# A change to a kernel

A Trainium2 kernel in Tile for eight cores. Each change is traced through the code before it is run; then its result is given, and at the end why.

## The inputs

From the reference program:

~~~python
D_MODEL = 1024
BATCH = 1
SEQ = 1024
DEPTH = 1
MIX_WIDTH = D_MODEL
RET_HEADS = 4
RET_DK = MIX_WIDTH // (2 * RET_HEADS)
RET_DV = MIX_WIDTH // (2 * RET_HEADS)
RET_WIDTH = RET_HEADS * RET_DV
RET_CHUNK = 128
DIFF_HEADS = 4
DIFF_DQK = MIX_WIDTH // (4 * DIFF_HEADS)
DIFF_DV = 2 * DIFF_DQK
DIFF_WIDTH = DIFF_HEADS * DIFF_DV
Q_BLOCK = 128
IN_SPLITS = [RET_HEADS * RET_DK, RET_HEADS * RET_DK, RET_WIDTH, RET_WIDTH,
             DIFF_HEADS * 2 * DIFF_DQK, DIFF_HEADS * 2 * DIFF_DQK, DIFF_WIDTH]
IN_COLS = sum(IN_SPLITS)
IN_OFFSETS = [int(o) for o in np.cumsum(IN_SPLITS)[:-1]]
PEER_HEADS = 8
PEER_TOPK = 16
N_KEYS = 128
N_EXPERTS = N_KEYS * N_KEYS
PEER_DQ = 256
PEER_TOKEN_BLOCK = 128
RMS_EPS = 1e-6
NEG_INF = -1e30
kernel_name = "hybrid_retnet_diffattn_peer"
_drawn_inputs = setup_float32
def setup_float32(seed: int = 0) -> dict:
    key = jax.random.key(0)
    ks = jax.random.split(key, 13)
    f = jnp.float32
    x = jax.random.normal(ks[0], (BATCH, SEQ, D_MODEL), f)
    norm_mix_g = 1.0 + 0.02 * jax.random.normal(ks[1], (DEPTH, D_MODEL), f)
    w_in = jax.random.normal(ks[2], (DEPTH, D_MODEL, IN_COLS), f) * D_MODEL ** -0.5
    diff_lambda = 0.1 * jax.random.normal(ks[3], (DEPTH, 4, DIFF_DQK), f)
    diff_subln_g = 1.0 + 0.02 * jax.random.normal(ks[4], (DEPTH, DIFF_DV), f)
    w_out = jax.random.normal(ks[5], (DEPTH, MIX_WIDTH, D_MODEL), f) * MIX_WIDTH ** -0.5
    norm_ffn_g = 1.0 + 0.02 * jax.random.normal(ks[6], (DEPTH, D_MODEL), f)
    peer_wq = jax.random.normal(ks[7], (DEPTH, D_MODEL, PEER_HEADS * PEER_DQ), f) * D_MODEL ** -0.5
    peer_subkeys = jax.random.normal(ks[8], (DEPTH, PEER_HEADS, 2, N_KEYS, PEER_DQ // 2), f) * (PEER_DQ // 2) ** -0.5
    peer_u = jax.random.normal(ks[9], (DEPTH, N_EXPERTS, D_MODEL), f) * D_MODEL ** -0.5
    peer_v = jax.random.normal(ks[10], (DEPTH, N_EXPERTS, D_MODEL), f) * PEER_TOPK ** -0.5
    final_norm_g = 1.0 + 0.02 * jax.random.normal(ks[11], (D_MODEL,), f)
    return {"x": x, "norm_mix_g": norm_mix_g, "w_in": w_in, "diff_lambda": diff_lambda,
            "diff_subln_g": diff_subln_g, "w_out": w_out, "norm_ffn_g": norm_ffn_g,
            "peer_wq": peer_wq, "peer_subkeys": peer_subkeys, "peer_u": peer_u,
            "peer_v": peer_v, "final_norm_g": final_norm_g}
def setup_float32(seed=0):
    import zlib
    import numpy as np
    out = dict(_drawn_inputs(seed))
    spreads = {}
    factors = {'diff_lambda': 7.069, 'diff_subln_g': 4.006, 'norm_ffn_g': 9.808, 'final_norm_g': 8.041}
    for name, (base, spread) in spreads.items():
        noise = np.random.default_rng([zlib.crc32(name.encode()), seed]).standard_normal(out[name].shape)
        drawn = base * np.exp(spread * noise) if base else spread * noise
        out[name] = __import__('jax').numpy.asarray(drawn.astype(out[name].dtype))
    for name, factor in factors.items():
        out[name] = (out[name] * factor).astype(out[name].dtype)
    return out
def setup_inputs():
    return {k: jnp.asarray(v).astype(jnp.bfloat16) for k, v in setup_float32(0).items()}
~~~

## The kernel

This version passes the check below. Parts that the changes do not touch are left out, as marked.

~~~python
from contextlib import ExitStack
import numpy as np
import ml_dtypes
import concourse.bass as bass
import concourse.tile as tile
from concourse import mybir
from concourse.replica_groups import get_hbm_peer
F32 = mybir.dt.float32
F16 = mybir.dt.float16
BF = mybir.dt.bfloat16
U16 = mybir.dt.uint16
OP = mybir.AluOpType
AF = mybir.ActivationFunctionType
AX = mybir.AxisListType
# ... lines 15 to 21 left out
def _tables():
    r = np.arange(128)
    m = np.arange(128)
    dmask = np.zeros((8, 128, 2, 4, 128), np.float64)
# ... lines 26 to 28 left out
    for c in range(8):
# ... lines 30 to 34 left out
        for u in range(2):
            for d in range(4):
                dist = 256 * d + qoff[None, :] - koff[u][:, None]
                dmask[c, :, u, 3 - d, :] = np.where(dist >= 0, np.exp(lg * np.maximum(dist, 0)), 0.0) * 128.0 ** -0.5
            causal[c, :, u, :] = np.where(qoff[:, None] >= koff[u][None, :], 0.0, -1e30)
            causT[c, :, u, :] = causal[c, :, u, :].T
# ... lines 41 to 45 left out
    return dict(
        dmask=dmask.astype(np.float16),
# ... lines 48 to 53 left out
        ones=np.ones((128, 128), np.float16),
        idf=np.eye(128).astype(np.float16),
        idb=np.eye(128).astype(ml_dtypes.bfloat16),
# ... lines 57 to 59 left out
def kernel(tc, ins, outs):
    nc = tc.nc
    tab = {k: nc.inline_tensor(np.ascontiguousarray(v), name="tab_" + k) for k, v in _tables().items()}
    x, w_in, w_out, wq = ins["x"], ins["w_in"], ins["w_out"], ins["peer_wq"]
    out = outs[0]
    ET = mybir.EngineType
    spid = nc.sync.snap(nc.sync.partition_id())
    spar = nc.sync.snap(spid % 2)
    shead = nc.sync.snap(spid // 2)
    V, S, G, T = nc.vector, nc.scalar, nc.gpsimd, nc.tensor
    K = 1024
# ... lines 71 to 75 left out
    with ExitStack() as es:
        cst = es.enter_context(tc.sbuf_pool(name="cst", bufs=1))
        big = es.enter_context(tc.sbuf_pool(name="big", bufs=1))
        sm = es.enter_context(tc.sbuf_pool(name="sm", bufs=3))
        ph = ExitStack()
        pools = [ph.enter_context(tc.psum_pool(name="psA1", bufs=3)), ph.enter_context(tc.psum_pool(name="psB1", bufs=2))]
        def bt(shape, dt, off, name):
            return big.tile(shape, dt, offset=int(off), name=name)
        def pa(shape, dt, name):
            return pools[0].tile(shape, dt, name=name, tag="a")
        def pb(shape, dt, name):
            return pools[1].tile(shape, dt, name=name, tag="b")
        idf = cst.tile([128, 128], F16, name="idf")
        idb = cst.tile([128, 128], BF, name="idb")
        gmix = cst.tile([128, 8], BF, name="gmix")
        gffn = cst.tile([128, 8], BF, name="gffn")
        xt = [bt([128, 2, 1024], BF, (96 + 4 * q) * K, f"x{q}") for q in range(2)]
        xv = x[0].rearrange("(i e two r) d -> e two r i d", e=2, two=2, r=64)
        def load_x(hf):
            for e in range(2):
                nc.sync.dma_start(
                    out=xt[hf][64 * e:64 * e + 64, :, :],
                    in_=xv[e, bass.ds(spar, 1), :, 2 * hf:2 * hf + 2, :].rearrange("o r i d -> (o r) i d"))
        win = {s: bt([128, 8, 128], BF, (112 + 2 * z) * K, f"win{s}") for z, s in enumerate((1, 5, 0, 4))}
        wvg = bt([128, 8, 3, 128], BF, 120 * K, "wvg")
        wv = w_in[0].rearrange("(k p) (s h c) -> s p k h c", p=128, s=7, h=4)
        wdst = {s: win[s][:] for s in (1, 5, 0, 4)}
        for z, s in enumerate((2, 6, 3)):
# ... lines 104 to 121 stand in the diff
        qB = bt([128, 512], F16, 134 * K, "qB")
        for t in kA + [qA]:
            G.memset(t[64:128, :], 0.0)
        for t in kB + [qB]:
            G.memset(t[0:64, :], 0.0)
        G.memset(qA[64:65, :], 1.0)
        G.memset(qB[0:1, :], 1.0)
        for u in range(2):
            G.memset(kA[u][96:97, :], 1.0)
            G.memset(kB[u][32:33, :], 1.0)
        negh = cst.tile([128, 16], F32, name="negh")
        G.memset(negh[:], -0.5)
        vv = [bt([128, 4, 2, 130], F16, 138 * K + 2304 * u, f"vv{u}") for u in range(2)]
        G.memset(vv[0][:, :, :, 128:130], 1.0)
        nmw = [[bt([128, 128], F16, 183 * K + 1024 + 256 * (4 * z + i), f"nmw{z}{i}") for i in range(4)] for z in range(2)]
        for z in range(2):
            for i in range(4):
                G.memset(nmw[z][i][:], 0.0)
        for u in range(2):
            kpsrc = tab["kpos"][bass.ds(spid, 1), u, :, :].rearrange("o p j -> (o p) j")
            nc.sync.dma_start(out=kA[u][64:65, :], in_=kpsrc)
# ... lines 143 to 155 stand in the diff
            G.tensor_tensor(out=dst, in0=dst, in1=negh[0:n, 0:dst.shape[1]], op=OP.pow)
        ss4 = cst.tile([128, 4], F32, name="ss4")
        rs4 = cst.tile([128, 4], F32, name="rs4")
        rs4h = cst.tile([128, 4], F32, name="rs4h")
        xT = bt([128, 8, 512], F16, 145 * K, "xT")
        rB = bt([128, 512], F32, 165 * K, "rB")
        wz = bt([128, 512], BF, 155 * K, "wz")
        V.memset(wz[:], 0.0)
        def warm(n):
            ps = pa([128, 512], F32, "warm")
            for _ in range(n):
                T.matmul(ps[:], wz[:, 0:128], wz[:], start=True, stop=True)
        def xpose(hf):
            for z in range(2):
                ps = (pb if hf == 0 else pa)([128, 4, 2, 128], BF, f"pt{hf}{z}")
                for k in range(4):
                    for j in range(2):
# ... lines 173 to 180 stand in the diff
        def norm_sq(js):
# ... lines 182 to 188 stand in the diff
        def norms():
            V.tensor_scalar(out=rs4[:], in0=ss4[:], scalar1=1.0 / 1024, scalar2=1e-6, op0=OP.mult, op1=OP.add)
# ... lines 191 to 218 stand in the diff
        def proj_vg(b):
            ps = pb([128, 384], F32, "pp")
            for kt in range(8):
                T.matmul(ps[:], xT[:, kt, b * 128:(b + 1) * 128], wvg[:, kt, :, :].rearrange("p s c -> p (s c)"), start=kt == 0, stop=kt == 7)
            vlast = S.activation(out=vv[0][:, b, :, 0:128], in_=ps[:, 0:256].rearrange("p (s c) -> p s c", s=2), func=AF.Copy, scale=rs4[:, b:b + 1])
            th = sm.tile([128, 128], F32, name="th", bufs=2)
            rg = sm.tile([128, 128], F32, name="rg", bufs=2)
            S.activation(out=th[:], in_=ps[:, 256:384], func=AF.Tanh, scale=rs4h[:, b:b + 1])
            V.tensor_scalar(out=rg[:], in0=ps[:, 256:384], scalar1=rs4[:, b:b + 1], scalar2=None, op0=OP.mult)
            V.scalar_tensor_tensor(out=sil[:, b, :], in0=th[:], scalar=1.0, in1=rg[:], op0=OP.add, op1=OP.mult)
            return vlast
        ysend = bt([128, 8, 2, 64], F16, 161 * K, "ysend")
        yrecv = bt([128, 2, 8, 64], F16, 163 * K, "yrecv")
        nlam = cst.tile([128, 1], F32, name="nlam")
        gsf = cst.tile([128, 128], F32, name="gsf")
        PT, smk = {}, {}
        halves = ((qA, kA, 96), (qB, kB, 32))
        def blk(i):
            return slice(i * 128, (i + 1) * 128)
        psS = {}
        def att_s(i, z):
            n = i + 1
            q_, k_, row = halves[z]
            ps = psS[i, z] = pa([128, 2, 512], F32, "psS")
            for u in range(2):
                if i:
                    T.matmul(ps[:, u, 0:i * 128], q_[:, blk(i)], k_[u][:, 0:i * 128], start=True, stop=True)
                T.matmul(ps[:, u, blk(i)], q_[:, blk(i)], k_[u][:, blk(i)], start=True, stop=False)
                T.matmul(ps[:, u, blk(i)], idb[:], causal[:, 0, u, :], start=False, stop=True)
            with nc.allow_low_precision("row max rounded to fp16"):
                V.tensor_reduce(out=nmw[z][i][:, row:row + 1], in_=ps[:, :, 0:n * 128], axis=AX.XY, op=OP.max, negate=True)
        def att_p(i, z):
            q_, k_, row = halves[z]
            pn = psS[i, z][:, 0, 0:128]
            T.matmul(pn, nmw[z][i][:], idf[:], start=True, stop=True)
            S.activation(out=q_[row:row + 1, blk(i)], in_=psS[i, z][row:row + 1, 0, 0:128], func=AF.Copy)
        def att_t(i, z):
            n = i + 1
            q_, k_, row = halves[z]
            ps = pa([128, 2, 4, 128], F32, "psT")
            for u in range(2):
                for kb in range(n):
                    T.matmul(ps[:, u, kb, :], k_[u][:, blk(kb)], q_[:, blk(i)], start=True, stop=kb != i)
                    if kb == i:
                        T.matmul(ps[:, u, kb, :], idb[:], causal[:, 1, u, :], start=False, stop=True)
            PT[i, z] = bt([128, 2, 4, 128], F16, (96 + 4 * i + 2 * z) * K, f"PT{i}{z}")
            S.activation(out=PT[i, z][:, :, 0:n, :], in_=ps[:, :, 0:n, :], func=AF.Exp)
# ... lines 266 to 322 stand in the diff
        def load_u(e1):
            un[e1] = bt([128, 1024], BF, ((155, 157, 159, 171, 173, 175, 177, 179, 181)[e1 % 9]) * K, f"un{e1}")
            return nc.sync.dma_start(out=un[e1][:], in_=uview[bass.ds(spid * 2048 + e1 * 128, 128), :])
        def upose(e1, eng=None):
            pt = pb([128, 8, 128], BF, "pu")
            for kt in range(8):
                T.transpose(pt[:, kt, :], un[e1][:, kt * 128:(kt + 1) * 128], idb[:])
            eng = eng or ("a" if e1 % 2 else "v")
            if eng == "a":
                S.activation(out=uT[e1][:], in_=pt[:], func=AF.Copy)
            else:
                V.tensor_copy(out=uT[e1][:], in_=pt[:])
        with tc.manual_schedule(engines={ET.PE}):
            warm(9)
            norm_sq((0, 1))
            xpose(0)
            xpose(1)
# ... lines 340 to 354 stand in the diff
        blk8 = cst.tile([128, 128], F32, name="blk8")
        blk4 = cst.tile([64, 64], F32, name="blk4")
        rep4 = cst.tile([4, 64], BF, name="rep4")
# ... lines 358 to 371 stand in the diff
            skn = bt([128, 16, 128], BF, 88 * K, "skn")
# ... lines 373 to 388 stand in the diff
                    peer = get_hbm_peer(arm.pa)
                    for (d, s_), sem in zip(remote[:3], cc.sems):
# ... lines 391 to 412 stand in the diff
            nc.sync.dma_start(out=blk8[:], in_=tab["blk8"][:, :])
            nc.sync.dma_start(out=blk4[:], in_=tab["blk4"][:, :])
# ... lines 415 to 482 stand in the diff
        for e1 in range(4):
            load_v(e1)
        def skpose():
            for q in range(2):
                pt = pb([128, 8, 128], BF, "pu")
                for kt in range(8):
# ... lines 489 to 522 stand in the diff
            Sc = bt([128, 16, 128], F32, 152 * K, "Sc")
            def q_mm(g):
                ps = pb([128, 4, 128], F32, "pq")
                for j in range(4):
                    hs = g * 4 + j
                    for kt in range(8):
                        T.matmul(ps[:, j, :], wqs[:, kt, hs * 128:(hs + 1) * 128], xnT[:, kt, :], start=kt == 0, stop=kt == 7)
                V.tensor_copy(out=qT[:, g * 4:g * 4 + 4, :], in_=ps[:])
            def s_mm(g):
                ps2 = pb([128, 4, 128], F32, "pq")
                for j in range(4):
                    hs = g * 4 + j
                    T.matmul(ps2[:, j, :], qT[:, hs, :], skT[:, hs, :], start=True, stop=True)
                S.activation(out=Sc[:, g * 4:g * 4 + 4, :], in_=ps2[:], func=AF.Copy)
            q_mm(0)
            x2T = bt([128, 8, 128], F16, 176 * K, "x2T")
            pgf = pb([128, 128], F32, "pgf")
            T.matmul(pgf[:], rep8[:], g8[:], start=True, stop=True)
            V.tensor_copy(out=gfp[:], in_=pgf[:])
            pgf4 = pb([64, 256], F32, "pgf4")
            T.matmul(pgf4[:], rep4[:], g4[:], start=True, stop=True)
            V.tensor_copy(out=gfp4[:], in_=pgf4[:])
            pxt = pb([128, 8, 128], F16, "pxt")
            for kt in range(8):
                T.transpose(pxt[:, kt, :], x2h[:, kt * 128:(kt + 1) * 128], idf[:])
            S.activation(out=x2T[:], in_=pxt[:], func=AF.Copy)
# ... lines 549 to 554 stand in the diff
            nc.sync.dma_start(out=iotax[:], in_=tab["iotax"][:, :, :])
            vals = bt([128, 16, 16], F32, 180 * K, "vals")
            idxs = cst.tile([128, 16, 16], U16, name="idxs")
            cand = bt([128, 8, NCAND], F32, 181 * K, "cand")
            ctop = cst.tile([128, 8, 16], F32, name="ctop")
            cpos = cst.tile([128, 8, 16], U16, name="cpos")
            W3 = cst.tile([128, 3, 8, 16], F16, name="W3")
            WT = cst.tile([128, 3, 128], F16, name="WT")
            def topk():
                for hs in range(16):
                    S2 = sm.tile([128, 128], F32, name="S2", bufs=2)
                    V.max(out=vals[:, hs, 0:8], in_=Sc[:, hs, :])
                    V.match_replace(out=S2[:], in_to_replace=vals[:, hs, 0:8], in_values=Sc[:, hs, :], imm_value=BIGNEG)
# ... lines 568 to 570 left out
                idf16 = sm.tile([128, 16, 16], F16, name="idf16", bufs=1)
# ... lines 572 to 574 left out
                for (a0, a1) in ((0, 1), (1, 2), (2, 3), (3, 4), (4, 5), (5, 8), (8, 16)):
                    n, na = SEG[a0], a1 - a0
                    o = int(START[a0])
                    V.tensor_tensor(
                        out=cand[:, :, o:o + n * na].rearrange("p h (a n) -> p h a n", a=na),
                        in0=vh[:, :, 0, a0:a1].unsqueeze(3).to_broadcast([128, 8, na, n]),
                        in1=vh[:, :, 1, 0:n].unsqueeze(2).to_broadcast([128, 8, na, n]),
                        op=OP.add)
                for h in range(8):
                    c2 = sm.tile([128, NCAND], F32, name="c2", bufs=2)
# ... lines 585 to 589 left out
                ce = sm.tile([128, 8, 16], F32, name="ce", bufs=1)
                V.tensor_tensor(out=ce[:], in0=ctop[:], in1=ctop[:, :, 0:1].to_broadcast([128, 8, 16]), op=OP.subtract)
                S.activation(out=ce[:], in_=ce[:], func=AF.Exp)
                csum = sm.tile([128, 8], F32, name="csum", bufs=1)
                V.tensor_reduce(out=csum[:], in_=ce[:], axis=AX.X, op=OP.add)
                crec = sm.tile([128, 8], F32, name="crec", bufs=1)
                V.reciprocal(out=crec[:], in_=csum[:])
                V.tensor_tensor(out=W3[:, 0, :, :], in0=ce[:], in1=crec[:].unsqueeze(2).to_broadcast([128, 8, 16]), op=OP.mult)
                pf = sm.tile([128, 8, 16], F16, name="pf", bufs=1)
                V.tensor_copy(out=pf[:], in_=cpos[:])
                d1 = sm.tile([128, 8, 15], F16, name="d1", bufs=1)
                V.tensor_tensor(out=d1[:], in0=ih[:, :, 0, 1:16], in1=ih[:, :, 0, 0:15], op=OP.subtract)
# ... lines 602 to 606 left out
                bsum = sm.tile([128, 8, 16], F16, name="bsum", bufs=1)
                isum = sm.tile([128, 8, 16], F16, name="isum", bufs=1)
                def b4(ap, n):
                    return ap.unsqueeze(1).to_broadcast([128, 8, n, 16])
                with nc.allow_low_precision("small exact integers"):
                    V.tensor_tensor(out=ge[:, :, 0:15, :], in0=pf[:].unsqueeze(2).to_broadcast([128, 8, 15, 16]), in1=b4(startx, 15), op=OP.is_ge)
                    V.tensor_tensor(out=tmp[:, :, 0:15, :], in0=ge[:, :, 0:15, :], in1=b4(dstartx, 15), op=OP.mult)
                    V.tensor_reduce(out=bsum[:], in_=tmp[:, :, 0:15, :].rearrange("p h a k -> p h k a"), axis=AX.X, op=OP.add)
                    V.tensor_tensor(out=bsum[:], in0=pf[:], in1=bsum[:], op=OP.subtract)
                    V.tensor_tensor(out=tmp[:, :, 0:15, :], in0=ge[:, :, 0:15, :], in1=d1[:].unsqueeze(3).to_broadcast([128, 8, 15, 16]), op=OP.mult)
                    V.tensor_reduce(out=isum[:], in_=tmp[:, :, 0:15, :].rearrange("p h a k -> p h k a"), axis=AX.X, op=OP.add)
                    V.tensor_tensor(out=W3[:, 1, :, :], in0=isum[:], in1=ih[:, :, 0, 0:1].to_broadcast([128, 8, 16]), op=OP.add)
                    V.tensor_tensor(out=ge[:], in0=bsum[:].unsqueeze(2).to_broadcast([128, 8, 16, 16]), in1=b4(iota16, 16), op=OP.is_equal)
                    V.tensor_tensor(out=tmp[:], in0=ge[:], in1=ih[:, :, 1, :].unsqueeze(3).to_broadcast([128, 8, 16, 16]), op=OP.mult)
                    V.tensor_reduce(out=W3[:, 2, :, :], in_=tmp[:].rearrange("p h a k -> p h k a"), axis=AX.X, op=OP.add)
            def wpose():
                ptw = pb([128, 3, 128], F16, "ptw")
                for q in range(3):
                    T.transpose(ptw[:, q, :], W3[:, q, :, :].rearrange("p h k -> p (h k)"), idf[:])
                V.tensor_copy(out=WT[:], in_=ptw[:])
            act = bt([128, 8, 16, 128], F16, 112 * K, "act")
            def u_mm(e1):
                for hf in range(2):
                    ps = pa([128, 512], F32, "pact")
                    for kt in range(8):
                        T.matmul(ps[:], uT[e1][:, kt, :], xall[:, :, kt, hf * 64:(hf + 1) * 64], start=kt == 0, stop=kt == 7)
# ... lines 633 to 661 left out
            def g_send(i):
                cc = cc_[0]
                inc = cc.remote_dma_broadcast_einops(gdst[i][:], gs[i][:], remote_sem=cc.sems[i], rearrange="R p S e t -> S p R e t")
# ... lines 665 to 669 left out
            def v_mm(i):
# ... lines 671 to 679 left out
                for db in range(8):
                    single = last and db >= 6
                    if db % 2 == 0 or single:
                        po = pa([128, 2, 128], F32, "pv")
# ... lines 684 to 706 left out
                inc = cc.remote_dma_broadcast_einops(orecv[i][:], os_[:], remote_sem=cc.sems[8 + i], rearrange="R p S t k -> S p R t k")
# ... lines 708 to 750 left out
            def r_send(i):
                fo = fin[i]
                cc = cc_[0]
                inc = cc.remote_dma_broadcast_einops(frecv[i][:], fo[:], remote_sem=cc.sems[16 + i], repeat="R p c -> S p R c")
# ... lines 755 to 782 left out
~~~

## The check

Each version is built for the chip and then run in the instruction-level simulator with its race detector on. The run must end, and the outputs must be finite and agree with the reference within bounds. A version can fail by a data race, a semaphore race, a deadlock, NaN or inf, wrong values, a read of memory that it has not written, or a refusal by the build. The simulator fills memory that was never written with NaN and refuses most reads of bytes that still belong to an earlier tile. Tile gives a tile its slot at its first write; tiles of one tag take their slots in the order in which the code first writes them, while other ready work may be reordered; a deadlock over slots is found when the kernel is built. The race detector takes semaphore waits and drains, with what follows from them, as order. Queue order serves between TensorE's matmuls and transposes, except in the row-tile case below; on another engine it does not order a compute instruction's write after an earlier compute instruction's read, whatever the distance. It also counts as data races, when nothing orders them, two engines on one PSUM bank and 32-partition quadrant, reads included; two matmuls from different row tiles of one tiling mode into one bank and quadrant; and two Pool instructions in which different Q7 cores both read or both write the same 16 partitions, the cores being counted from each operand's start partition. A wait on an engine's compute instruction covers its earlier compute instructions. Most reads of SBUF or PSUM bytes last written under another tensor's name are refused, padding included.

## Change 1, to the kernel above

~~~diff
--- before.py
+++ after.py
@@ -104,18 +104,20 @@
             wdst[s] = wvg[:, :, z, :]
         def load_w(s):
             nc.sync.dma_start(out=wdst[s], in_=wv[s, :, :, bass.ds(shead, 1), :].rearrange("p k o c -> p k (o c)"))
+        nc.scalar.dma_start(out=idb[:], in_=tab["idb"][:, :])
+        nc.scalar.dma_start(out=gmix[:], in_=ins["norm_mix_g"][0].rearrange("(k p) -> p k", p=128), allow_slow_non_contiguous=True)
         wrm = cst.tile([128, 1], F32, name="wrm")
         G.memset(wrm[:], 0.0)
         S.activation(out=wrm[:], in_=wrm[:], func=AF.Exp)
-        nc.scalar.dma_start(out=idb[:], in_=tab["idb"][:, :])
-        nc.scalar.dma_start(out=gmix[:], in_=ins["norm_mix_g"][0].rearrange("(k p) -> p k", p=128), allow_slow_non_contiguous=True)
+        ones = cst.tile([128, 128], F16, name="ones")
         load_x(0)
         load_x(1)
-        for s in (1, 5, 4, 0, 2, 6, 3):
-            load_w(s)
-        nc.scalar.dma_start(out=idf[:], in_=tab["idf"][:, :])
-        ones = cst.tile([128, 128], F16, name="ones")
-        nc.scalar.dma_start(out=ones[:], in_=tab["ones"][:, :])
+        load_w(5)
+        nc.sync.dma_start(out=idf[:], in_=tab["idf"][:, :])
+        load_w(1)
+        nc.sync.dma_start(out=ones[:], in_=tab["ones"][:, :])
+        load_w(4)
+        load_w(0)
         kA = [bt([128, 512], F16, (129 + 2 * u) * K, f"kA{u}") for u in range(2)]
         kB = [bt([128, 512], F16, (130 + 2 * u) * K, f"kB{u}") for u in range(2)]
         qA = bt([128, 512], F16, 133 * K, "qA")
@@ -143,13 +145,17 @@
             nc.sync.dma_start(out=kB[u][0:1, :], in_=kpsrc)
         causal = bt([128, 2, 2, 128], BF, 128 * K, "causal")
         nc.sync.dma_start(out=causal[:], in_=tab["causal"][bass.ds(spid, 1), :, :, :, :].rearrange("o p z u j -> (o p) z u j"))
+        for z in (2, 6, 3):
+            load_w(z)
         dmask = bt([128, 2, 4, 128], F16, 126 * K, "dmask")
-        nc.sync.dma_start(out=dmask[:], in_=tab["dmask"][bass.ds(spid, 1), :, :, :, :].rearrange("o p u d m -> (o p) u d m"))
         dl = cst.tile([128, 4, 64], BF, name="dl")
-        nc.sync.dma_start(out=dl[:], in_=ins["diff_lambda"][0:1, :, :].to_broadcast([128, 4, 64]))
         gsub = cst.tile([128, 128], BF, name="gsub")
-        nc.sync.dma_start(out=gsub[:], in_=ins["diff_subln_g"][0:1, :].to_broadcast([128, 128]))
-        nc.sync.dma_start(out=gffn[:], in_=ins["norm_ffn_g"][0].rearrange("(k p) -> p k", p=128), allow_slow_non_contiguous=True)
+        def load_misc():
+            first = nc.sync.dma_start(out=dl[:], in_=ins["diff_lambda"][0:1, :, :].to_broadcast([128, 4, 64]))
+            nc.sync.dma_start(out=gsub[:], in_=ins["diff_subln_g"][0:1, :].to_broadcast([128, 128]))
+            nc.sync.dma_start(out=gffn[:], in_=ins["norm_ffn_g"][0].rearrange("(k p) -> p k", p=128), allow_slow_non_contiguous=True)
+            nc.sync.dma_start(out=dmask[:], in_=tab["dmask"][bass.ds(spid, 1), :, :, :, :].rearrange("o p u d m -> (o p) u d m"))
+            return first
         gmf = cst.tile([128, 8], F32, name="gmf")
         V.tensor_copy(out=gmf[:], in_=gmix[:])
         def pow_rstd(dst, n):
@@ -173,8 +179,8 @@
                         kt = 4 * z + k
                         T.transpose(ps[:, k, j, :], xt[hf][:, j, kt * 128:(kt + 1) * 128], idb[:])
                 cols = slice(hf * 256, (hf + 1) * 256)
-                if z == 0:
-                    V.tensor_tensor(out=xT[:, 0:4, cols], in0=ps[:].rearrange("p k j m -> p k (j m)"), in1=gmf[:, 0:4].unsqueeze(2).to_broadcast([128, 4, 256]), op=OP.mult)
+                if z == 0 or hf == 0:
+                    V.tensor_tensor(out=xT[:, 4 * z:4 * z + 4, cols], in0=ps[:].rearrange("p k j m -> p k (j m)"), in1=gmf[:, 4 * z:4 * z + 4].unsqueeze(2).to_broadcast([128, 4, 256]), op=OP.mult)
                 else:
                     for k in range(4):
                         S.activation(out=xT[:, 4 + k, cols], in_=ps[:, k, :, :].rearrange("p j m -> p (j m)"), func=AF.Copy, scale=gmf[:, 4 + k:5 + k])
@@ -182,7 +188,7 @@
             for j in js:
                 src = xt[j // 2][:, j % 2, :]
                 junk = bt([128, 1024], BF, (167 + 2 * (j % 2)) * K, f"junk{j}")
-                if j % 2:
+                if j != 2:
                     S.activation(out=junk[:], in_=src, func=AF.Square, accum_out=ss4[:, j:j + 1])
                 else:
                     V.scalar_tensor_tensor(out=junk[:], in0=src, scalar=1.0, in1=src, op0=OP.mult, op1=OP.mult, accum_out=ss4[:, j:j + 1])
@@ -191,28 +197,29 @@
             pow_rstd(rs4[:], 128)
             V.tensor_scalar(out=rs4h[:], in0=rs4[:], scalar1=0.5, scalar2=None, op0=OP.mult)
         def norm_rows():
-            pr = pb([128, 4, 128], F32, "prB")
+            pr = pa([128, 4, 128], F32, "prB")
             for j in range(4):
-                dg = sm.tile([128, 128], F16, name="dg", bufs=2)
+                dg = sm.tile([128, 128], F16, name="dg", bufs=4)
                 V.tensor_scalar(out=dg[:], in0=idf[:], scalar1=rs4[:, j:j + 1], scalar2=None, op0=OP.mult)
                 T.matmul(pr[:, j, :], ones[:], dg[:], start=True, stop=True)
             S.activation(out=rB[:], in_=pr[:].rearrange("p j m -> p (j m)"), func=AF.Copy)
         kr = [bt([128, 512], F16, (135 + u) * K, f"kr{u}") for u in range(2)]
         qr = bt([128, 512], F16, 137 * K, "qr")
         sil = bt([128, 4, 128], F32, 143 * K, "sil")
-        def proj(s):
-            ps = pb([128, 512], F32, "pp")
-            for kt in range(8):
+        def proj_mm(s, kts, ps=None):
+            if ps is None:
+                ps = pa([128, 512], F32, "pp")
+            for kt in kts:
                 T.matmul(ps[:], win[s][:, kt, :], xT[:, kt, :], start=kt == 0, stop=kt == 7)
+            return ps
+        def proj_ev(s, ps):
             if s == 1:
-                norm_rows()
-            if s == 1:
-                V.tensor_tensor(out=kr[0][:], in0=ps[:], in1=rB[:], op=OP.mult)
+                return V.tensor_tensor(out=kr[0][:], in0=ps[:], in1=rB[:], op=OP.mult)
             elif s == 0:
                 V.tensor_tensor(out=qr[:], in0=ps[:], in1=rB[:], op=OP.mult)
             elif s == 5:
                 V.tensor_tensor(out=kA[0][0:64, :], in0=ps[0:64, :], in1=rB[0:64, :], op=OP.mult)
-                return V.tensor_tensor(out=kB[0][64:128, :], in0=ps[64:128, :], in1=rB[64:128, :], op=OP.mult)
+                V.tensor_tensor(out=kB[0][64:128, :], in0=ps[64:128, :], in1=rB[64:128, :], op=OP.mult)
             else:
                 V.scalar_tensor_tensor(out=qA[0:64, :], in0=ps[0:64, :], scalar=0.125, in1=rB[0:64, :], op0=OP.mult, op1=OP.mult)
                 V.scalar_tensor_tensor(out=qB[64:128, :], in0=ps[64:128, :], scalar=0.125, in1=rB[64:128, :], op0=OP.mult, op1=OP.mult)
@@ -266,57 +273,64 @@
         def att_r(i):
             n = i + 1
             smk[i] = bt([128, 2, 4, 128], F16, (145, 147, 167, 169)[i] * K, f"smk{i}")
-            ps = pa([128, 2, 4, 128], F32, "pr")
             for u in range(2):
+                ps = pb([128, 4, 128], F32, "pr")
                 for kb in range(n):
-                    T.matmul(ps[:, u, kb, :], kr[u][:, blk(kb)], qr[:, blk(i)], start=True, stop=True)
-            V.tensor_tensor(out=smk[i][:, :, 0:n, :], in0=ps[:, :, 0:n, :], in1=dmask[:, :, 3 - i:4, :], op=OP.mult)
+                    T.matmul(ps[:, kb, :], kr[u][:, blk(kb)], qr[:, blk(i)], start=True, stop=True)
+                V.tensor_tensor(out=smk[i][:, u, 0:n, :], in0=ps[:, 0:n, :], in1=dmask[:, u, 3 - i:4, :], op=OP.mult)
         po = {}
         pos = {}
         def att_av(i):
-            po = pa([128, 3, 130], F32, "po")
+            late = i < 2
+            po = (pa if late else pb)([128, 3, 130], F32, "po")
             kbs = [(u, kb) for u in range(2) for kb in range(i + 1)]
             for z in range(3):
                 w = 129
                 for t, (u, kb) in enumerate(kbs):
                     lhs = smk[i] if z == 0 else PT[i, z - 1]
                     T.matmul(po[:, z, 0:w], lhs[:, u, kb, :], vv[u][:, kb, min(z, 1), 0:w], start=t == 0, stop=t == len(kbs) - 1)
+            if late:
+                pos[i] = po
+                return
             pos[i] = bt([128, 3, 130], F32, (112 + 2 * i) * K, f"pos{i}")
             if i % 2:
                 S.activation(out=pos[i][:, :, 0:129], in_=po[:, :, 0:129], func=AF.Copy)
             else:
                 V.tensor_copy(out=pos[i][:, :, 0:129], in_=po[:, :, 0:129])
         def att_norm(g):
-            ss = sm.tile([128, 2, 2], F32, name="ssy", bufs=2)
-            rs = sm.tile([128, 4], F32, name="rsy", bufs=2)
-            rs3 = rs[:].rearrange("p (z j) -> p z j", z=2)
+            ssr = sm.tile([128, 2], F32, name="ssr", bufs=2)
+            ssd = sm.tile([128, 2], F32, name="ssd", bufs=2)
             for j in (1, 0):
-                i = 2 * g + j
                 jk = sm.tile([128, 128], F16, name="jk", bufs=2)
-                S.activation(out=jk[:], in_=pos[i][:, 0, 0:128], func=AF.Square, accum_out=ss[:, 0, j:j + 1])
+                S.activation(out=jk[:], in_=pos[2 * g + j][:, 0, 0:128], func=AF.Square, accum_out=ssr[:, j:j + 1])
+            V.tensor_scalar(out=ssr[:], in0=ssr[:], scalar1=4.0 / 128, scalar2=4e-6, op0=OP.mult, op1=OP.add)
+            pow_rstd(ssr[:], 128)
+            dyl = {}
+            for j in (1, 0):
+                p_ = pos[2 * g + j]
                 rz = sm.tile([128, 2], F32, name="rz", bufs=4)
-                V.reciprocal(out=rz[:].unsqueeze(2), in_=pos[i][:, 1:3, 128:129])
+                V.reciprocal(out=rz[:].unsqueeze(2), in_=p_[:, 1:3, 128:129])
                 V.tensor_tensor(out=rz[:, 1:2], in0=rz[:, 1:2], in1=nlam[:], op=OP.mult)
-                dy = pos[i][:, 1, 0:128]
-                V.tensor_scalar(out=dy, in0=dy, scalar1=rz[:, 0:1], scalar2=None, op0=OP.mult)
-                V.scalar_tensor_tensor(out=dy, in0=pos[i][:, 2, 0:128], scalar=rz[:, 1:2], in1=dy, op0=OP.mult, op1=OP.add)
+                dy = dyl[j] = bt([128, 128], F32, (112 + 2 * j) * K, f"dy{j}")[:] if g == 0 else p_[:, 1, 0:128]
+                V.tensor_scalar(out=dy, in0=p_[:, 1, 0:128], scalar1=rz[:, 0:1], scalar2=None, op0=OP.mult)
+                V.scalar_tensor_tensor(out=dy, in0=p_[:, 2, 0:128], scalar=rz[:, 1:2], in1=dy, op0=OP.mult, op1=OP.add)
                 jk2 = sm.tile([128, 128], F16, name="jk", bufs=2)
-                S.activation(out=jk2[:], in_=dy, func=AF.Square, accum_out=ss[:, 1, j:j + 1])
-            V.tensor_scalar(out=rs3[:, 0, :], in0=ss[:, 0, :], scalar1=4.0 / 128, scalar2=4e-6, op0=OP.mult, op1=OP.add)
-            V.tensor_scalar(out=rs3[:, 1, :], in0=ss[:, 1, :], scalar1=1.0 / 128, scalar2=1e-6, op0=OP.mult, op1=OP.add)
-            pow_rstd(rs[:], 128)
+                V.scalar_tensor_tensor(out=jk2[:], in0=dy, scalar=1.0, in1=dy, op0=OP.mult, op1=OP.mult, accum_out=ssd[:, j:j + 1])
+            V.tensor_scalar(out=ssd[:], in0=ssd[:], scalar1=1.0 / 128, scalar2=1e-6, op0=OP.mult, op1=OP.add)
+            pow_rstd(ssd[:], 128)
             yy = sm.tile([128, 2, 2, 128], F16, name="yy", bufs=2)
             for j in range(2):
                 i = 2 * g + j
-                V.scalar_tensor_tensor(out=yy[:, 0, j, :], in0=pos[i][:, 0, 0:128], scalar=rs3[:, 0, j:j + 1], in1=sil[:, i, :], op0=OP.mult, op1=OP.mult)
-                V.scalar_tensor_tensor(out=yy[:, 1, j, :], in0=pos[i][:, 1, 0:128], scalar=rs3[:, 1, j:j + 1], in1=gsf[:], op0=OP.mult, op1=OP.mult)
+                V.scalar_tensor_tensor(out=yy[:, 0, j, :], in0=pos[i][:, 0, 0:128], scalar=ssr[:, j:j + 1], in1=sil[:, i, :], op0=OP.mult, op1=OP.mult)
+            for j in range(2):
+                V.scalar_tensor_tensor(out=yy[:, 1, j, :], in0=dyl[j], scalar=ssd[:, j:j + 1], in1=gsf[:], op0=OP.mult, op1=OP.mult)
             return yy
         def att_yT(g, yy):
             pty = pb([128, 2, 2, 128], F16, "pty")
             for k in range(2):
                 for j in range(2):
                     T.transpose(pty[:, k, j, :], yy[:, k, j, :], idf[:])
-            V.tensor_copy(out=ysend[:, 4 * g:4 * g + 4, :, :].rearrange("p (j s) k m -> p k j s m", j=2), in_=pty[:].rearrange("p k j (s m) -> p k j s m", s=2))
+            return V.tensor_copy(out=ysend[:, 4 * g:4 * g + 4, :, :].rearrange("p (j s) k m -> p k j s m", j=2), in_=pty[:].rearrange("p k j (s m) -> p k j s m", s=2))
         uT = [bt([128, 8, 128], BF, 2 * K * (e + 4), f"uT{e}") for e in range(16)]
         uview = ins["peer_u"][0]
         un = {}
@@ -340,15 +354,6 @@
             norm_sq((2, 3))
             norms()
             warm(12)
-        lp = bt([128, 2, 64], F32, 183 * K, "lp")
-        lsum = sm.tile([128, 2], F32, name="lsum")
-        lex = sm.tile([128, 2], F32, name="lex")
-        dl4 = dl[:].rearrange("p (a b) d -> p a b d", b=2)
-        V.tensor_tensor(out=lp[:], in0=dl4[:, :, 0, :], in1=dl4[:, :, 1, :], op=OP.mult)
-        V.tensor_reduce(out=lsum[:], in_=lp[:], axis=AX.X, op=OP.add)
-        S.activation(out=lex[:], in_=lsum[:], func=AF.Exp)
-        V.scalar_tensor_tensor(out=nlam[:], in0=lex[:, 1:2], scalar=-0.2, in1=lex[:, 0:1], op0=OP.add, op1=OP.subtract)
-        V.tensor_scalar(out=gsf[:], in0=gsub[:], scalar1=0.8, scalar2=None, op0=OP.mult)
         gfp = cst.tile([128, 128], BF, name="gfp")
         g8 = cst.tile([8, 128], BF, name="g8")
         rep8 = cst.tile([8, 128], BF, name="rep8")
@@ -358,14 +363,13 @@
         g4 = cst.tile([4, 256], BF, name="g4")
         gfp4 = cst.tile([64, 256], BF, name="gfp4")
         gff = cst.tile([128, 8], F32, name="gff")
-        V.tensor_copy(out=gff[:], in_=gffn[:])
         ups = iter(range(16))
         def up(k=1, eng=None):
             for _ in range(k):
                 upose(next(ups), eng)
         def after(inst, dep):
             tc.add_manual_dep(inst.ins, dep.ins.name, mybir.DependencyInfo(mybir.DependencyClass.Sync, mybir.DependencyReason.DATA), reason="bulk loads follow the key/value exchange")
-        remote = [(kr[1][:], kr[0][:]), (kA[1][0:64, :], kA[0][0:64, :]), (kB[1][64:128, :], kB[0][64:128, :]), (vv[1][:], vv[0][:])]
+        remote = [(kA[1][0:64, :], kA[0][0:64, :]), (kB[1][64:128, :], kB[0][64:128, :]), (kr[1][:], kr[0][:]), (vv[1][:], vv[0][:])]
         with tc.manual_schedule(engines={ET.PE, ET.SP}):
             wo = bt([128, 8, 1024], BF, 72 * K, "wo")
             wov = w_out[0].rearrange("(k p) d -> p k d", p=128)
@@ -373,16 +377,16 @@
             skT = bt([128, 16, 128], BF, 92 * K, "skT")
             wqs = bt([128, 8, 2048], BF, 40 * K, "wqs")
             def load_q(kt):
-                nc.sync.dma_start(out=wqs[:, kt, :], in_=wq[0, kt * 128:(kt + 1) * 128, :])
+                return nc.sync.dma_start(out=wqs[:, kt, :], in_=wq[0, kt * 128:(kt + 1) * 128, :])
             def load_wo(q):
                 return nc.sync.dma_start(out=wo[:, 2 * q:2 * q + 2, :], in_=wov[:, 2 * q:2 * q + 2, :])
-            proj(1)
-            kdone = proj(5)
-            after(load_u(0), kdone)
-            for e1 in range(1, 9):
-                load_u(e1)
-            load_wo(0)
-            load_wo(1)
+            xown = bt([128, 1024], BF, 153 * K, "xown")
+            p5 = proj_mm(5, range(8))
+            p1 = proj_mm(1, range(4))
+            norm_rows()
+            proj_mm(1, range(4, 8), p1)
+            proj_ev(5, p5)
+            kdone = proj_ev(1, p1)
             U = [(3, 0), (3, 1), (2, 0), (2, 1), (1, 0), (1, 1), (0, 0), (0, 1)]
             with tc.collective(replica_groups=GROUPS, shared_outs=[d for d, _ in remote], sems=4, stream="kv") as cc:
                 for arm in tc.SwitchCoreId([ET.Pool], n=128):
@@ -391,22 +395,43 @@
                         cc.remote_dma(d, s_, remote_sem=sem, pid=peer.peer_pid, routing_id=peer.peer_routing_id, dma_engine_mask=peer.peer_dma_mask)
                 for (d, s_), sem in zip(remote[:3], cc.sems):
                     cc.wait_inc(sem, 16, acquire=[d])
-                proj_vg(0)
-                proj_vg(1)
-                proj(4)
+                proj_ev(4, proj_mm(4, range(8)))
+                proj_ev(0, proj_mm(0, range(8)))
+                after(load_misc(), kdone)
+                for e1 in range(9):
+                    load_u(e1)
+                load_wo(0)
+                lp = bt([128, 2, 64], F32, 183 * K, "lp")
+                lsum = sm.tile([128, 2], F32, name="lsum")
+                lex = sm.tile([128, 2], F32, name="lex")
+                dl4 = dl[:].rearrange("p (a b) d -> p a b d", b=2)
+                V.tensor_tensor(out=lp[:], in0=dl4[:, :, 0, :], in1=dl4[:, :, 1, :], op=OP.mult)
+                V.tensor_reduce(out=lsum[:], in_=lp[:], axis=AX.X, op=OP.add)
+                S.activation(out=lex[:], in_=lsum[:], func=AF.Exp)
+                V.scalar_tensor_tensor(out=nlam[:], in0=lex[:, 1:2], scalar=-0.2, in1=lex[:, 0:1], op0=OP.add, op1=OP.subtract)
+                V.tensor_scalar(out=gsf[:], in0=gsub[:], scalar1=0.8, scalar2=None, op0=OP.mult)
+                V.tensor_copy(out=gff[:], in_=gffn[:])
                 att_s(*U[0])
                 att_s(*U[1])
+                proj_vg(0)
+                att_p(*U[0])
+                att_t(*U[0])
+                att_s(*U[2])
+                proj_vg(1)
+                att_p(*U[1])
+                att_t(*U[1])
+                att_s(*U[3])
                 proj_vg(2)
-                att_s(*U[2])
-                att_p(*U[0])
-                att_p(*U[1])
-                att_t(*U[0])
+                att_p(*U[2])
+                att_t(*U[2])
+                att_s(*U[4])
                 vdone = proj_vg(3)
                 for arm in tc.SwitchCoreId([ET.Pool], n=128):
                     peer = get_hbm_peer(arm.pa)
                     cc.remote_dma(vv[1][:], vv[0][:], remote_sem=cc.sems[3], pid=peer.peer_pid, routing_id=peer.peer_routing_id, dma_engine_mask=peer.peer_dma_mask)
                 cc.wait_inc(cc.sems[3], 16, acquire=[vv[1][:]])
-            after(load_wo(2), vdone)
+            after(load_wo(1), vdone)
+            load_wo(2)
             load_wo(3)
             nc.sync.dma_start(out=g8[:], in_=ins["final_norm_g"][:].rearrange("(k c) -> k c", k=8))
             nc.sync.dma_start(out=rep8[:], in_=tab["rep8"][:, :])
@@ -415,68 +440,45 @@
             nc.sync.dma_start(out=rep4[:], in_=tab["rep4"][:, :])
             nc.sync.dma_start(out=g4[:], in_=ins["final_norm_g"][:].rearrange("(k c) -> k c", k=4))
             nc.sync.dma_start(out=skn[:], in_=ins["peer_subkeys"][0].rearrange("h s k d -> k (h s) d"))
-            load_q(0)
-            load_q(1)
-            proj(0)
-            att_s(*U[3])
-            att_p(*U[2])
-            att_t(*U[1])
-            up()
-            att_s(*U[4])
+            nc.sync.dma_start(out=xown[:], in_=x[0, bass.ds(spid * 128, 128), :])
+            for kt in range(5):
+                load_q(kt)
             att_p(*U[3])
-            att_t(*U[2])
+            att_t(*U[3])
+            att_s(*U[5])
             att_r(3)
-            up()
-            load_u(9)
-            load_u(10)
-            load_q(2)
-            att_s(*U[5])
             att_p(*U[4])
-            att_t(*U[3])
-            up()
+            att_t(*U[4])
             att_s(*U[6])
+            att_r(2)
             att_p(*U[5])
-            att_t(*U[4])
-            att_r(2)
-            up()
-            load_u(11)
-            load_u(12)
-            load_q(3)
+            att_t(*U[5])
             att_s(*U[7])
+            att_av(3)
             att_p(*U[6])
-            att_t(*U[5])
-            up()
-            att_p(*U[7])
             att_t(*U[6])
             att_r(1)
-            up()
-            load_u(13)
-            load_u(14)
-            load_q(4)
+            att_p(*U[7])
             att_t(*U[7])
-            att_r(0)
-            up()
-            load_u(15)
-            load_q(5)
-            load_q(6)
-            load_q(7)
-            att_av(3)
             att_av(2)
             yy1 = att_norm(1)
+            att_r(0)
             att_av(1)
             att_av(0)
             yy0 = att_norm(0)
             up(2)
             att_yT(1, yy1)
-            up(1)
-            att_yT(0, yy0)
             up(2)
+            ydone = att_yT(0, yy0)
             ph.close()
             pools[0] = es.enter_context(tc.psum_pool(name="psA", bufs=4))
             pools[1] = es.enter_context(tc.psum_pool(name="psB", bufs=4))
+            after(load_q(5), ydone)
+            load_q(6)
+            load_q(7)
+            for e1 in range(9, 16):
+                load_u(e1)
         xchg(yrecv[:], ysend[:], "y", rearrange="R p S k m -> S p k R m")
-        xown = bt([128, 1024], BF, 153 * K, "xown")
-        nc.sync.dma_start(out=xown[:], in_=x[0, bass.ds(spid * 128, 128), :])
         vt = [bt([128, 1024], BF, 2 * K * e, f"v{e}") for e in range(16)]
         def load_v(e1):
             nc.sync.dma_start(out=vt[e1][:], in_=ins["peer_v"][0][bass.ds(spid * 2048 + e1 * 128, 128), :])
@@ -489,34 +491,40 @@
                     T.transpose(pt[:, kt, :], skn[:, q * 8 + kt, :], idb[:])
                 V.tensor_copy(out=skT[:, q * 8:q * 8 + 8, :], in_=pt[:])
         with tc.manual_schedule(engines={ET.PE}):
-            up(2)
-            skpose()
+            up(5)
             x2h = bt([128, 1024], F16, 150 * K, "x2h")
-            sx = sm.tile([128, 2], F32, name="sx", bufs=1)
+            sx = sm.tile([128, 3], F32, name="sx", bufs=1)
+            n_sq = 0
             for hf in range(2):
-                c = slice(hf * 512, hf * 512 + 512)
                 px = pa([128, 512], F32, "px")
                 for kind in range(2):
                     for h in range(4):
                         kb = kind * 4 + h
-                        T.matmul(px[:], yrecv[:, kind, 2 * h:2 * h + 2, :].rearrange("p r m -> p (r m)"), wo[:, kb, c], start=kb == 0, stop=kb == 7)
-                V.tensor_tensor(out=x2h[:, c], in0=px[:], in1=xown[:, c], op=OP.add)
-                jx = bt([128, 512], F16, (144 + hf) * K, f"jx{hf}")
-                S.activation(out=jx[:], in_=x2h[:, c], func=AF.Square, accum_out=sx[:, hf:hf + 1])
+                        T.matmul(px[:], yrecv[:, kind, 2 * h:2 * h + 2, :].rearrange("p r m -> p (r m)"), wo[:, kb, hf * 512:hf * 512 + 512], start=kb == 0, stop=kb == 7)
+                for o_, w in (((0, 512),) if hf == 0 else ((0, 256), (256, 256))):
+                    c = slice(hf * 512 + o_, hf * 512 + o_ + w)
+                    V.tensor_tensor(out=x2h[:, c], in0=px[:, o_:o_ + w], in1=xown[:, c], op=OP.add)
+                    jx = bt([128, w], F16, (144 + hf) * K + o_ * 2, f"jx{hf}{o_}")
+                    S.activation(out=jx[:], in_=x2h[:, c], func=AF.Square, accum_out=sx[:, n_sq:n_sq + 1])
+                    n_sq += 1
+            skpose()
             up(2)
             rx = sm.tile([128, 1], F32, name="rx", bufs=1)
-            V.tensor_scalar(out=rx[:], in0=sx[:, 0:1], scalar1=sx[:, 1:2], scalar2=1.0 / 1024, op0=OP.add, op1=OP.mult)
-            V.tensor_scalar(out=rx[:], in0=rx[:], scalar1=1e-6, scalar2=None, op0=OP.add)
+            V.tensor_scalar(out=sx[:, 0:1], in0=sx[:, 0:1], scalar1=1024e-6, scalar2=None, op0=OP.add)
+            V.tensor_scalar(out=sx[:, 0:1], in0=sx[:, 0:1], scalar1=sx[:, 1:2], scalar2=None, op0=OP.add)
+            V.tensor_scalar(out=rx[:], in0=sx[:, 2:3], scalar1=sx[:, 0:1], scalar2=1.0 / 1024, op0=OP.add, op1=OP.mult)
             pow_rstd(rx[:], 128)
-            dgx = sm.tile([128, 128], F16, name="dg", bufs=2)
+            dgx = sm.tile([128, 128], F16, name="dg", bufs=4)
             V.tensor_scalar(out=dgx[:], in0=idf[:], scalar1=rx[:], scalar2=None, op0=OP.mult)
             xnT = cst.tile([128, 8, 128], F16, name="xnT")
-            pxn = [pb([128, 4, 128], F32, "pxn") for _ in range(2)]
-            for kt in range(8):
-                T.matmul(pxn[kt // 4][:, kt % 4, :], x2h[:, kt * 128:(kt + 1) * 128], dgx[:], start=True, stop=True)
-            V.tensor_tensor(out=xnT[:, 0:4, :], in0=pxn[0][:], in1=gff[:, 0:4].unsqueeze(2).to_broadcast([128, 4, 128]), op=OP.mult)
-            for kt in range(4, 8):
-                S.activation(out=xnT[:, kt, :], in_=pxn[1][:, kt - 4, :], func=AF.Copy, scale=gff[:, kt:kt + 1])
+            pxn = [pb([128, 4, 128], F32, "pxn") for _ in range(3)]
+            slot = {4: (0, 0), 5: (0, 1), 6: (0, 2), 0: (1, 0), 1: (1, 1), 2: (1, 2), 3: (1, 3), 7: (2, 0)}
+            for kt, (b, j) in slot.items():
+                T.matmul(pxn[b][:, j, :], x2h[:, kt * 128:(kt + 1) * 128], dgx[:], start=True, stop=True)
+            V.tensor_tensor(out=xnT[:, 0:4, :], in0=pxn[1][:], in1=gff[:, 0:4].unsqueeze(2).to_broadcast([128, 4, 128]), op=OP.mult)
+            for kt in (4, 5, 6):
+                S.activation(out=xnT[:, kt, :], in_=pxn[0][:, kt - 4, :], func=AF.Copy, scale=gff[:, kt:kt + 1])
+            V.tensor_scalar(out=xnT[:, 7, :], in0=pxn[2][:, 0, :], scalar1=gff[:, 7:8], scalar2=None, op0=OP.mult)
             xall = bt([128, 8, 8, 128], F16, 96 * K, "xall")
             xchg(xall[:], xnT[:], "x", repeat="R p k t -> S p R k t")
             qT = bt([128, 16, 128], F16, 160 * K, "qT")
@@ -549,6 +557,7 @@
             for g in range(1, 4):
                 q_mm(g)
                 s_mm(g - 1)
+                up(2 if g == 1 else 1)
             dec = bt([128, 736], F16, 183 * K - 384, "dec")
             nc.sync.dma_start(out=dec[:], in_=tab["dec"][:, :])
             iotax = bt([128, 128, 16], F16, 183 * K + 1536 - 384, "iotax")
~~~

### Trace

1. The hunks, in order.
 - Hunk 1: `idb` and `gmix` load earlier. `ones` and `idf` move to the sync queue. Weight loads become 5, 1, 4, 0.
 - Hunk 2: weights 2, 6, 3 load after `causal`. `load_misc` holds `dl`, `gsub`, `gffn`, `dmask`.
 - Hunk 3: for hf 0, `xpose` evacuates both z on Vector.
 - Hunk 4: squares j=0,1,3 go to Scalar.
 - Hunk 5: `pr` moves to tag "a", `dg` gets bufs=4, and `proj` splits into `proj_mm` and `proj_ev` on tag "a".
 - Hunk 6: `att_r` uses two one-bank "b" tiles. `att_av` keeps i<2 in PSUM. `att_norm` gets `ssr`, `ssd`, `dy`.
 - Hunks 7 and 8: the lambda block moves. `remote` is reordered, `xown` moves forward, and p5, p1 and `norm_rows` interleave.
 - Hunk 9: attention is rescheduled. Loads of `un` 9..15 go to the end, behind `ydone`.
 - Hunk 10: `up` calls are redistributed. `sx` has three columns, and `pxn` has three tiles.
 - Hunk 11: `up(2 if g == 1 else 1)` enters the q/s loop.

2. Do the early loads precede their readers? `idb` and `gmix` are written by DMAs before `xpose` and `gmf`. `idf` and `ones` are loaded before `norm_rows`. `wdst` has keys 2, 6, 3, so `for z in (2, 6, 3): load_w(z)` is valid. `V.tensor_copy(out=gff[:], in_=gffn[:])` and the lambda block follow `load_misc()`. `att_r` reads `dmask` later still. These close.

3. Hunk 3 indices: for z=1, `4 * z:4 * z + 4` gives 4:8, matching `gmf[:, 4:8]`. There is one PSUM input and the output is in SBUF, so it is legal. Hunk 4: `ss4[:, j:j + 1]` is still written for all four j. Closed.

4. PSUM tags in the first phase: the largest "a" tile is [128,2,512] F32, 4 KiB or two banks. Three slots take 6 banks, and "b" takes two banks: 8 in all. `p5`, `p1` and `pr` hold the three "a" slots together. `proj_mm(1, range(4, 8), p1)` allocates nothing, and then p5 and p1 are read; pr is read in `norm_rows`. `kt == 0` and `kt == 7` still bound p1's group, and pr is in another slot. Closed.

5. Attention slots: `att_s(U0)` and `att_s(U1)` take two "a" slots, `att_t(U0)` the third. `att_s(U2)` needs U0's slot, released by the Scalar read in `att_p(U0)`, which is earlier on TensorE. In the middle, `att_p(U3)`, `att_t(U3)`, `att_s(U5)` repeat this with U4 live. At the end `att_t(U7)` finishes before `att_av(1)` and `att_av(0)` take two "a" slots, held until `yy0`. `up` and `att_yT` use "b", so no cycle arises here.

6. `att_norm(0)` reads `pos` in PSUM. `V.scalar_tensor_tensor(out=dy, in0=p_[:, 2, 0:128], ... in1=dy` has one PSUM tensor, and `dy` is SBUF at 112K and 114K, over finished `win` tiles. The `yy` instructions likewise pair PSUM with SBUF. Scalar's and Vector's reads of one bank are in one tile, whose accesses are tracked by bank. Closed.

7. `remote` reordering: `vv` stays at index 3, and `cc.sems[3]` still belongs to it; `remote[:3]` are kA, kB, kr, each with its own semaphore. `kdone` is now the kr write, on the same engine after the kA and kB writes. Closed.

8. `xown` at 153K to 155K: `xT` occupies 145K to 153K and `wz` begins at 155K. `jx` pieces are 144K+1024 B, 145K+512 B, 145K+512 to 146K. `sx` columns 0, 1, 2 are all written and all summed, with 1024e-6/1024 = 1e-6. Closed.

9. `pxn` slots: `slot` maps 4,5,6 to tile 0, 0..3 to tile 1, 7 to tile 2. Readers use `kt - 4` on tile 0, all of tile 1, and column 0 of tile 2. Three of four "b" slots are held. Closed.

10. Does `ups` still reach 16? Before: seven single calls in attention, then 2, 1, 2, then 2, 2, total 16. After: 2 and 2 around `att_yT(1, yy1)`, then 5, 2, and in the loop 2+1+1. That is 4+5+2+4 = 15. An unseen further `next(ups)` in the old code would have run past `range(16)`, so no unseen `up` call supplies e1=15. On the printed lines `uT[15]` is read by `u_mm` without a transpose into it. A left-out direct `upose(15)` would be the only rescue.

11. Which e1 fall in the new loop calls? 0..3 precede `ydone`, `up(5)` takes 4..8, and the next `up(2)` takes 9, 10. So g=1 takes 11, 12; g=2 takes 13; g=3 takes 14. Offsets from `load_u`: un[11] (index 2) is 159K to 161K, un[12] 171K, un[13] 173K, un[14] 175K to 177K.

12. Do those bytes have new owners by then? `qT = bt([128, 16, 128], F16, 160 * K, "qT")` covers 160K to 164K, overlapping un[11]. `Sc` is 8 KiB at 152K to 160K, also overlapping un[11] at 159K. `x2T` at 176K to 178K overlaps un[14]. Previously every `upose` came before `q_mm(0)`, so these tiles were free.

13. Trace it under TensorE's manual order. `q_mm(0)` matmuls run, and `V.tensor_copy(out=qT[:, g * 4:g * 4 + 4, :], in_=ps[:])` is qT's first write, so it needs 160K. That space is held by un[11] until its accessors end, the last being `T.transpose(pt[:, kt, :], un[e1][...], idb[:])` for e1=11. In `for g in range(1, 4)` that transpose stands after `s_mm(0)`, which reads `qT[:, hs, :]`. The cycle: qT's write waits for un[11]'s release, the release for upose(11), upose(11) for its place behind `s_mm(0)`, and `s_mm(0)` for qT.

14. Can another order escape? If qT took its space first, `load_u(11)` would wait for qT's release, whose last printed readers include `s_mm(2)`, behind upose(11) in TensorE's order. That closes the cycle too. The same holds for Sc, whose first write is in `s_mm(0)`. Were the overlap instead taken in program order without waiting for release, upose(11) would read bytes last written as qT.

15. Weighing: the slot cycle around un[11] and qT holds on every schedule and is found while the kernel is built. On the printed lines the missing 16th transpose leaves `uT[15]` unwritten. The forecast is a deadlock over the space at 159K to 164K, with a read of qT's bytes the alternative.

Verdict before the run: it deadlocks (chance of passing: 3 in 100).

### Result

The version deadlocked.

~~~text
concourse.bass_interp.DeadlockException: Deadlock detected!
Tile v4_1414 (needed by I-1854, InstDMACopy from kernel.py::484) is waiting for a slot of tag 'offset=8192 bytes=2048 bufs=1 align_bytes=32' of pool 'big' (bufs=1); all of that tag's slots are held by uT0_206.
Tile qT_1581 (needed by I-1616, InstTensorCopy from kernel.py::538) is waiting for a slot of tag 'offset=163840 bytes=4096 bufs=1 align_bytes=32' of pool 'big' (bufs=1); live tiles on the bytes of that tag's free slots: un11_1394.
Tile x2T_1617 (needed by I-1633, InstActivation from kernel.py::556) is waiting for a slot of tag 'offset=180224 bytes=2048 bufs=1 align_bytes=32' of pool 'big' (bufs=1); live tiles on the bytes of that tag's free slots: un14_1400.
If the tiles on a line above must be live at the same time, raise bufs= for their tag or give some of them another tag.
If tiles on the same bytes must be live at the same time, give one of them other bytes, for example with offset= or a larger ring window.
Core 0, ins I-1669, InstMatmult from kernel.py::543 deadlocked waiting for instruction I-1616, InstTensorCopy from kernel.py::538 to complete in instruction I-1669
Core 0, ins I-1670, InstMatmult from kernel.py::543 deadlocked waiting for instruction I-1616, InstTensorCopy from kernel.py::538 to complete in instruction I-1670
Core 0, ins I-1670, InstMatmult from kernel.py::543 deadlocked waiting for instruction I-1669, InstMatmult from kernel.py::543 to start in instruction I-1670
Core 0, ins I-1671, InstMatmult from kernel.py::543 deadlocked waiting for instruction I-1670, InstMatmult from kernel.py::543 to start in instruction I-1671
Core 0, ins I-1672, InstMatmult from kernel.py::543 deadlocked waiting for instruction I-1670, InstMatmu
~~~

## Trying a fix

Steps 12 and 13 found it: qT_1581 at offset 163840 needs un11_1394's bytes, x2T_1617 at 180224 needs un14_1400's. Step 10's fifteen calls also leave uT[15] unwritten. All sixteen transposes must precede `q_mm(0)`; `up(2)` after `skpose()` becomes `up(7)`, ahead of the x exchange too.

~~~diff
--- before.py
+++ after.py
@@ -509,5 +509,5 @@
                     n_sq += 1
             skpose()
-            up(2)
+            up(7)
             rx = sm.tile([128, 1], F32, name="rx", bufs=1)
             V.tensor_scalar(out=sx[:, 0:1], in0=sx[:, 0:1], scalar1=1024e-6, scalar2=None, op0=OP.add)
@@ -558,5 +558,4 @@
                 q_mm(g)
                 s_mm(g - 1)
-                up(2 if g == 1 else 1)
             dec = bt([128, 736], F16, 183 * K - 384, "dec")
             nc.sync.dma_start(out=dec[:], in_=tab["dec"][:, :])
~~~

The calls now count 4 + 5 + 7 = 16, and un9 to un15 are read before qT, Sc and x2T are first written, so the space cycle has no edge left. Loads 13 to 15 wait only for transposes 4 to 6 in `up(5)`, earlier on TensorE. The `pu` tiles rotate in tag "b" before `pxn` takes three slots. The remaining risk is a race or wrong value in the rescheduled attention, which the build stop could have hidden. Chance of passing: 85 in 100.

The patched version passed the check.

The run confirms that the slot cycle is gone and that sixteen calls fit the iterator; the patched version was not run on a chip. It cures the fault and gives up the transposes inside the q/s loop. "must precede `q_mm(0)`" is too strong: un12 and un13, at 171K to 175K, share no bytes with `qT`, `Sc` or `x2T`, and un14 and un15, at 175K to 179K, share bytes only with `x2T` among the three, whose first write stands after `q_mm(0)`. Loads 13 to 15 also stand behind `ydone`. Other offsets in `load_u` could also break the cycle.

## Why change 1 failed

Tile will not give a tile its slot while another tile lives on those bytes, and under `manual_schedule` TensorE keeps the order in which the code writes its instructions. A transpose placed behind a reader of the waiting tile can therefore never free the bytes. The same offsets stood in `load_u` before the change, where all sixteen transposes preceded `q_mm(0)`. `v4` behind `uT0` is likely a consequence, since `u_mm` comes later.

On a chip. The build stops while the instructions are being ordered, so no program exists and nothing reaches a chip.

The trace in hindsight. The forecast was right, and by the right cause. Step 13 decided it, and step 12's overlap of un[14] with `x2T` is also in the message. `Sc` is not named there; its first write lies behind the blocked `s_mm(0)`.

False words: step 1 calls the loop edit "Hunk 11", but it is the thirteenth hunk. Its labels slip from the ninth hunk on: the `xown` tile and the interleaving of p5, p1 and `norm_rows` are in the ninth, the attention rescheduling is in the tenth and eleventh, and the `sx` and `pxn` edits are in the twelfth. Step 6 says that the `yy` instructions pair PSUM with SBUF; that is true only of the `yy[:, 0, j, :]` ones for g=0, since `yy[:, 1, j, :]` reads `dyl[j]` and `gsf`, both in SBUF.

Step 10's second fault, fifteen calls, is absent from the patched version: 4 + 5 + 7 = 16. That fault, stated without reserve in the try, rests on the printed lines: a direct `upose(15)` in the left-out ones would have removed it. No run reached a read of an untransposed `uT[15]`. Step 14's read of qT's bytes was an alternative only, and the message settles it as a slot deadlock.

To carry over. When reads of one tile move past the first write of another tile at a fixed offset, compare their byte ranges. Where they overlap, check that the last use of the earlier tile does not stand, on an engine whose order is kept, behind an instruction that depends on the later tile's first write. When calls that draw from an iterator move, recount them.
